# A change to a kernel

A Trainium2 kernel in raw Bass. Each change is traced through the code before it is run; then its result is given, and at the end why.

## The inputs

From the reference program:

~~~python
D_MODEL = 1024
BATCH = 1
SEQ = 1024
DEPTH = 1
N_MIXERS = 4
EPS = 1e-6
SB_HEADS = 16
SB_HEAD_DIM = D_MODEL // SB_HEADS
SB_WIDTH = SB_HEADS * SB_HEAD_DIM
SB_BLOCK = 128
HG_HEAD_DIM = 128
HG_WIDTH = D_MODEL
HG_HEADS = HG_WIDTH // HG_HEAD_DIM
HG_CHUNK = 64
M2_WIDTH = 2 * D_MODEL
M2_HEAD_DIM = 64
M2_HEADS = M2_WIDTH // M2_HEAD_DIM
M2_GROUPS = 8
M2_STATE = 128
M2_CONV = 4
M2_CHUNK = 128
M2_CONV_DIM = M2_WIDTH + 2 * M2_GROUPS * M2_STATE
M2_IN = M2_WIDTH + M2_CONV_DIM + M2_HEADS
RET_HEADS = 4
RET_QK_DIM = D_MODEL // RET_HEADS
RET_V_WIDTH = 2 * D_MODEL
RET_V_DIM = RET_V_WIDTH // RET_HEADS
RET_CHUNK = 128
RET_ROT_BASE = 10000.0
RET_IN = 2 * D_MODEL + 2 * RET_V_WIDTH
kernel_name = "hybrid_interleaved_sb_hgrn2_ssd_retention"
F32 = jnp.float32
_drawn_inputs = setup_inputs
def setup_inputs(seed: int = 0) -> dict:
    key = jax.random.key(seed)
    ks = jax.random.split(key, 24)
    nA, nB, nC, nD = (_layers_of(m) for m in range(N_MIXERS))
    def w(k, shape, fan_in):
        return jax.random.normal(k, shape, F32) * (fan_in ** -0.5)
    def gain(k, shape):
        return 1.0 + 0.02 * jax.random.normal(k, shape, F32)
    dt0 = jnp.exp(jax.random.uniform(ks[12], (nC, M2_HEADS), F32, math.log(1e-3), math.log(1e-1)))
    return {
        "x": jax.random.normal(ks[0], (BATCH, SEQ, D_MODEL), F32),
        "norm_g": gain(ks[1], (DEPTH, D_MODEL)),
        "sb_w_in": w(ks[2], (nA, D_MODEL, 4 * SB_WIDTH), D_MODEL),
        "sb_w_out": w(ks[3], (nA, SB_WIDTH, D_MODEL), SB_WIDTH),
        "hg_w_in": w(ks[4], (nB, D_MODEL, 4 * HG_WIDTH), D_MODEL),
        "hg_lb_logits": 0.5 * jax.random.normal(ks[5], (DEPTH, HG_WIDTH), F32),
        "hg_norm_g": gain(ks[6], (nB, HG_WIDTH)),
        "hg_w_out": w(ks[7], (nB, HG_WIDTH, D_MODEL), HG_WIDTH),
        "m2_w_in": w(ks[8], (nC, D_MODEL, M2_IN), D_MODEL),
        "m2_conv_w": w(ks[9], (nC, M2_CONV, M2_CONV_DIM), M2_CONV),
        "m2_conv_b": 0.02 * jax.random.normal(ks[10], (nC, M2_CONV_DIM), F32),
        "m2_dt_bias": dt0 + jnp.log(-jnp.expm1(-dt0)),
        "m2_a_log": jnp.log(jax.random.uniform(ks[13], (nC, M2_HEADS), F32, 1.0, 16.0)),
        "m2_d": gain(ks[14], (nC, M2_HEADS)),
        "m2_norm_g": gain(ks[15], (nC, M2_WIDTH)),
        "m2_w_out": w(ks[16], (nC, M2_WIDTH, D_MODEL), M2_WIDTH),
        "ret_w_in": w(ks[17], (nD, D_MODEL, RET_IN), D_MODEL),
        "ret_w_out": w(ks[18], (nD, RET_V_WIDTH, D_MODEL), RET_V_WIDTH),
        "final_g": gain(ks[19], (D_MODEL,)),
    }
def setup_inputs(seed=0):
    import zlib
    import numpy as np
    out = dict(_drawn_inputs(seed))
    spreads = {}
    factors = {'norm_g': 4.656, 'final_g': 2.838}
    for name, (base, spread) in spreads.items():
        noise = np.random.default_rng([zlib.crc32(name.encode()), seed]).standard_normal(out[name].shape)
        drawn = base * np.exp(spread * noise) if base else spread * noise
        out[name] = __import__('jax').numpy.asarray(drawn.astype(out[name].dtype))
    for name, factor in factors.items():
        out[name] = (out[name] * factor).astype(out[name].dtype)
    return out
~~~

## The kernel

This version passes the check below. Parts that the changes do not touch are left out, as marked.

~~~python
from contextlib import ExitStack
import concourse.bass as bass
from concourse import mybir
ALU = mybir.AluOpType
ACT = mybir.ActivationFunctionType
F32 = mybir.dt.float32
F32R = mybir.dt.float32r
U8 = mybir.dt.uint8
P = 128
D = 1024
S = 1024
HEADS = 16
HD = D // HEADS
PAIRS = HEADS // 2
KB = D // P
HALF = 512
GQ = HALF // P
SLOTS = 16
EPS = 1e-6
SCALE = HD ** -0.5
UNITS0 = 3
# ... lines 22 to 28 left out
        hh, grp = ((1, 1), (0, 0), (0, 1), (1, 0))[s // 4]
        blocks = (2 * (s % 4), 2 * (s % 4) + 1) if grp else (s % 4,)
# ... lines 31 to 36 left out
STEADY, LAST = plan(True), plan(False)
FIRST_SKIPS = 8
def t_base(p):
    if isinstance(p, int) and p == PAIRS:
        return t_base(PAIRS - 1) + T_PER_PAIR - 2
    return T_PER_PAIR * p + (2 - FIRST_SKIPS)
def av_base(p):
    return AV_PER_PAIR * p - FIRST_SKIPS
def is_last(p):
    return isinstance(p, int) and p == PAIRS - 1
def is_tail(p):
    return isinstance(p, int) and p == PAIRS
def is_first(p):
    return isinstance(p, int) and p == 0
def wait(eng, sem, value):
    if not isinstance(value, int) or value > 0:
        eng.wait_ge(sem, value)
# ... lines 54 to 71 left out
def evac_at(p, s):
# ... lines 73 to 77 left out
    if is_last(p):
        return ("g", s // 4 - 1, 2 * UNITS0 + 8 * p + s // 4 - 1) if s in (4, 8) else None
    return kind_of(p, s - 1), ((s - 1) % 4) // 2, number
def gate_at(p, s):
    evac = evac_at(p, s)
    if not evac or evac[0] != "g":
# ... lines 84 to 92 stand in the diff
EARLY = [(n, b) for n in [*range(PARTIAL_TILES), *ORDER[:BANKS]] for b in range(PAIRS - 1)]
EARLY_BY_SLOT = {(PAIRS - 1, s): n for s, n in zip(range(8, 16), (2, 2, 2, 1, 4, 3, 3, 3))}
EARLY_BY_SLOT |= {(PAIRS, s): 4 for s in range(5)}
X_COUNT = [sum(ORDER[m] >= PARTIAL_TILES for m in range(at % 4, at + 1, 4)) for at in range(2 * KB)]
PARTIAL_SLOTS = (11, 13)
WO_RING = 4
WO_BY_SLOT = {5: (0,), 6: (1,), 7: (2,), 8: (3,), 9: (4, 5), 10: (6,), 12: (7,)}
# ... lines 100 to 106 stand in the diff
        def sb(name, shape, dt=F32):
            return ctx.enter_context(nc.sbuf_tensor(name, shape, dt))
        def ps(name, shape, dt=F32):
            return ctx.enter_context(nc.psum_tensor(name, shape, dt))
# ... lines 111 to 119 stand in the diff
        stage = sb("stage", [P, 2, HALF])
        gate = sb("gate", [P, S])
        oT = sb("oT", [P, S])
        o_split = sb("o_split", [P, 2, HALF], F32R)
        ident = sb("ident", [P, P])
        restart = sb("restart", [P, S], U8)
        g_col = sb("g_col", [P, KB])
        ssq = sb("ssq", [P, 2 * KB])
        rstd = sb("rstd", [P, KB])
        mean_sq = sb("mean_sq", [P, KB])
        newton = sb("newton", [P, KB])
        eps_col = sb("eps_col", [P, 1])
# ... lines 132 to 155 stand in the diff
        x_squared = sem("x_squared")
# ... lines 157 to 165 stand in the diff
        w_hi = sem("w_hi")
        w_ready = sem("w_ready")
        proj_done = sem("proj_done")
        stage_ready = sem("stage_ready")
        qk_hi = sem("qk_hi")
        qk_split = sem("qk_split")
        gate_sig = sem("gate_sig")
        gate_ready = sem("gate_ready")
# ... lines 174 to 179 left out
        t_done = sem("t_done")
# ... lines 181 to 199 left out
        ssq_summed = sem("ssq_summed")
# ... lines 201 to 203 left out
        fg_loaded = sem("fg_loaded")
        out_ready = sem("out_ready")
# ... lines 206 to 212 stand in the diff
            eng.wait_ge(av_done, AV_PER_PAIR * (PAIRS - 1 + n // KB))
        def wo_lo_part(engine, n):
# ... lines 215 to 221 stand in the diff
            return [stage[:, 0, :], stage[:, 1, :]] if b % 2 else [oT[:, 0:HALF], oT[:, HALF:S]]
        def split_of(p, half):
            if is_tail(p):
# ... lines 225 to 232 stand in the diff
            with eng.Fori(0, (PAIRS - 2) // 2) as two:
                for odd in range(2):
# ... lines 235 to 241 left out
        def _(sp):
            wo_v = w_out.rearrange("(b p) n -> b p n", p=P)
            def load_w(n, half, buf, columns):
                wait(sp, w_ready, n - 1)
                sp.dma_start(w_raw[:, buf, :], w_in[bass.ds(columns, 1), half, :, :]
                             .rearrange("a p n -> (a p) n")).then_inc(w_loaded[buf], 16)
            def swap_k(p, par):
                sp.wait_ge(qk_split, 4 * p + 2)
                wait(sp, z_ready, SLOTS * p - SLOTS)
                for hh in range(2):
                    for to in range(2):
# ... lines 253 to 265 stand in the diff
            swap_k(0, 0)
            def slot(p, par, s):
                if s % 4 < 2 and not (isinstance(p, int) and p >= PAIRS - 1):
                    m = s // 4
                    columns = p + (2 * KB + 1, 1, 3 * KB, KB + 2)[m]
                    load_w(2 * (UNITS0 + 1 + m) + 8 * p + s % 4, s % 4, s % 4, columns)
# ... lines 272 to 321 left out
            for n in range(PARTIAL_TILES):
                sp.wait_ge(gate_ready, 2 * PAIRS - 1 + n)
                sp.dma_start(stage[:, n, :], x[n * P:(n + 1) * P, 0:HALF]).then_inc(xs_loaded[n], 16)
            sp.wait_ge(proj_done, 2 * UNITS0 + 8 * (PAIRS - 1) + 2)
            for b in range(PAIRS - 1):
                load_o(1, b)
            def load_x(n):
                wait(sp, y_sum, n - 3)
                if n == 0:
                    sp.wait_ge(t_done, t_base(PAIRS))
# ... lines 332 to 338 stand in the diff
            sp.wait_ge(a_ready, SLOTS * PAIRS)
            sp.dma_start(rest[:, 1, 0:S], final_g.rearrange("(a n) -> a n", a=1).to_broadcast([P, S])
# ... lines 341 to 350 left out
        def _(pe):
            def project(ring, bank, half, b):
                for n, (wl, hl) in enumerate(((0, 0), (0, 1), (1, 0))):
                    mm = nc.tensor.matmul(bank[:, :], w_split[:, ring, wl, b, :],
                                          hT[:, hl, b, half * HALF:(half + 1) * HALF],
                                          start=(b == 0 and n == 0), stop=(b == KB - 1 and n == 2))
                return mm
            def transpose_v(t_index, t_bank, half_index, buf):
                pe.wait_ge(stage_ready, half_index + 1)
                wait(pe, t_lo, t_index - 1)
                for b in range(GQ):
# ... lines 362 to 396 stand in the diff
                at = ORDER.index(n)
                partial = n < PARTIAL_TILES and b < PAIRS - 1
                last = PAIRS - 2 if partial else KB - 1
                first = PAIRS - 1 if n < PARTIAL_TILES and not partial else 0
                if n == 0 and partial or n == ORDER[0] and b == KB - 1 or n == KB:
                    pe.wait_ge(wo_ready, n // KB * KB + b + 1)
                if n in (0, GQ) and b < PAIRS - 1:
                    pe.wait_ge(o_loaded[n // GQ][b], 32)
# ... lines 405 to 419 left out
                if partial and b == last:
                    mm.then_inc(partial_done, 1)
                return mm
            def scores(p, par, s):
                hh, i = s // 8, s % 8
                width = P * (i + 1)
                if s == 0:
# ... lines 427 to 433 stand in the diff
                    c0, c1 = max(c, first), min(c + HALF, first + max(width, 2 * P))
                    for swapped in (False, True):
                        mm = nc.tensor.matmul(z[:, c0:c1], q, k_of(par, hh, swapped)[:, c0 - first:c1 - first],
                                              start=not swapped, stop=swapped)
                mm.then_inc(z_ready, 1)
            def project_part(p, s):
                half, b0, b1 = proj_part(p, s)
                unit = 0 if is_last(p) else s // 4
# ... lines 442 to 448 stand in the diff
                    mm.then_inc(proj_done, 1)
            def slot(p, par, s):
                q_late = is_first(p) and s == 0
# ... lines 452 to 464 left out
                for t, av, ahh, grp, j in av_at(p, s):
# ... lines 466 to 471 left out
                    for hl in range(2):
# ... lines 473 to 477 left out
                        mm = nc.tensor.matmul(o_ps[:, c:HALF], v_of(apar)[:, j, 2 * ahh:2 * ahh + 2, :]
                                              .rearrange("p x d -> p (x d)"), moving,
                                              start=(j == 0 and hl == 0),
                                              stop=(j == GQ * (grp + 1) - 1 and hl == 1))
                    mm.then_inc(av_done, 1)
                for t, av, thh, grp, j in units_at(p, s):
                    wait(pe, t_lo, t_base(p) + t - 1)
                    if j == 0:
# ... lines 486 to 492 stand in the diff
                project_out(*early.pop(0))
            for n in ORDER:
                for b in range(PAIRS - 1 if n in [*ORDER[:BANKS], *range(PARTIAL_TILES)] else 0, KB):
                    mm = project_out(n, b)
# ... lines 497 to 567 stand in the diff
                nc.scalar.activation(w_split[:, ring, 0, 4 * part:4 * part + 4, :],
                                     w_raw[:, part, :].rearrange("p (b n) -> p b n", b=4), ACT.Copy
                                     ).then_inc(w_hi, 1)
            act.wait_ge(w_hi, 2 * UNITS0 + 2)
            def slot(p, par, s):
# ... lines 573 to 592 stand in the diff
                    wait(act, o_gated, number - 1)
                    nc.scalar.activation(gate[:, half * HALF:(half + 1) * HALF], stage[:, half, :],
                                         ACT.Sigmoid).then_inc(gate_sig, 1)
                if s % 4 == 1 and av_at(p, s - 1) and (not is_tail(p) or s < 9):
                    _, av, ohh, grp, _ = av_at(p, s - 1)[-1]
                    act.wait_ge(av_done, av_base(p) + av + 1)
                    if ohh == 0:
                        wait(act, o_lo, 2 * p - 1 + grp)
# ... lines 601 to 604 left out
                for t, av, _, grp, j in (units_at(p, s - 1) if s else av_at(p, 0)):
# ... lines 606 to 609 left out
                    nc.scalar.activation(to, t_ps[t % 2][:, rel * P:HALF], ACT.Copy).then_inc(t_hi, 1)
                if s in (2, 6) and not is_first(p):
                    half = s // 4
                    act.wait_ge(o_gated, 2 * p - 1 + half)
                    if not is_tail(p):
                        wait(act, o_stored, 64 * (p - 1) + 32 * half)
                    nc.scalar.activation(split_of(p, half)[0], oT[:, half * HALF:(half + 1) * HALF],
                                         ACT.Copy).then_inc(o_hi, 1)
# ... lines 618 to 629 stand in the diff
                    v_hi(1 - par, s // 8, t_base(p) + t, t % 2)
                if s % 4 in (1, 2) and not is_last(p):
                    split_hi_w((UNITS0 + 1 + s // 4) % 2, s % 4 - 1, UNITS0 + 4 * p + s // 4 + 1)
                if is_last(p):
# ... lines 634 to 638 left out
            for at, n in enumerate(ORDER):
                act.wait_ge(y_sum, at + 1)
                wait(act, y_squared, at)
                nc.scalar.activation(rest[:, 0, 0:HALF], y_of(n), ACT.Square, accum_out=ssq[:, n:n + 1]
# ... lines 643 to 649 stand in the diff
                                         ).then_inc(out_ready_act, 1)
                    act.wait_ge(out_ready_act, b + 1)
                    act.dma_start(out[b * P:(b + 1) * P, 0:HALF], out_of(b)[0]).then_inc(stored[b % 2], 16)
                    if b < KB - 1:
                        act.wait_ge(out_ready, b + 1)
                        act.dma_start(out[b * P:(b + 1) * P, HALF:S], out_of(b)[1]).then_inc(stored[b % 2], 16)
# ... lines 656 to 658 left out
        def _(dve):
# ... lines 660 to 668 stand in the diff
                dve.wait_ge(rstd_ready, 5 * n + 1)
                nc.vector.tensor_tensor(t, r, r, ALU.mult).then_inc(rstd_ready, 1)
                dve.wait_ge(rstd_ready, 5 * n + 2)
                nc.vector.tensor_tensor(t, t, m, ALU.mult).then_inc(rstd_ready, 1)
                dve.wait_ge(rstd_ready, 5 * n + 3)
                nc.vector.tensor_scalar(t, t, -0.5, 1.5, ALU.mult, ALU.add).then_inc(rstd_ready, 1)
                dve.wait_ge(rstd_ready, 5 * n + 4)
# ... lines 676 to 732 stand in the diff
                for hh in range(2):
                    rows = slice(HD * hh, HD * hh + HD)
                    other = slice(HD - HD * hh, 2 * HD - HD * hh)
                    to = q_of(par, hh) if kind == "q" else k_of(par, hh, False)
                    last = nc.vector.tensor_tensor(to[other, cols], stage[rows, buf, :],
                                                   to[rows, cols].bitcast(F32), ALU.subtract)
                last.then_inc(qk_split, 1)
            def v_lo(par, half, t_index, t_bank):
                dve.wait_ge(t_hi, t_index + 1)
                blocks = slice(GQ * half, GQ * half + GQ)
                nc.vector.tensor_tensor(v_of(par)[:, blocks, 1:3, :],
# ... lines 744 to 764 stand in the diff
            def slot(p, par, s):
# ... lines 766 to 771 stand in the diff
                    half, number = gate_at(p, s)
                    dve.wait_ge(gate_sig, number + 1)
                    cols = slice(half * HALF, (half + 1) * HALF)
                    nc.vector.tensor_tensor(gate[:, cols], stage[:, half, :], gate[:, cols], ALU.mult
                                            ).then_inc(gate_ready, 1)
                if s % 4 == 1 and av_at(p, s - 1) and (not is_tail(p) or s < 9):
                    _, _, ohh, grp, _ = av_at(p, s - 1)[-1]
# ... lines 779 to 826 left out
            for at, n in enumerate(ORDER):
# ... lines 828 to 830 left out
                if n >= KB:
                    if b == 0:
                        dve.wait_ge(fg_loaded, 16)
                    wait(dve, stored[b % 2], 32 * (b // 2))
                    dve.wait_ge(y_sum, at)
                    weigh(b, 0)
                dve.wait_ge(y_done, at + 1)
                if n < PARTIAL_TILES:
# ... lines 839 to 845 stand in the diff
                                        ).then_inc(y_sum, 1)
                if n < KB:
                    continue
                dve.wait_ge(y_sum, at + 1)
                weigh(b, 1)
                dve.wait_ge(y_squared, n + 1)
# ... lines 852 to 864 stand in the diff
                                    pattern=[[-1, P]], channel_multiplier=1).then_inc(consts_ready, 1)
            nc.gpsimd.memset(restart[:, 0:S - P], 0)
            pool.wait_ge(consts_ready, 2)
            nc.gpsimd.tensor_copy(restart[:, S - P:S], ident[:, :]).then_inc(restart_ready, 1)
            def lo_w(n, ring, part):
                pool.wait_ge(w_hi, n + 1)
# ... lines 871 to 877 stand in the diff
                    half = s // 4
                    pool.wait_ge(o_summed, 4 * p - 1 + half)
                    pool.wait_ge(gate_ready, 2 * p - 1 + half)
                    cols = slice(half * HALF, (half + 1) * HALF)
                    nc.gpsimd.tensor_tensor(oT[:, cols], oT[:, cols], gate[:, cols], ALU.mult
                                            ).then_inc(o_gated, 1)
                if is_tail(p):
# ... lines 885 to 891 stand in the diff
                pool.wait_ge(scan_done, SLOTS * p + s + 1)
                nc.gpsimd.tensor_tensor(a, a, rest[:, s % 2, S + 1 - width:S + 1], ALU.mult
                                        ).then_inc(a_ready, 1)
                if s % 2 and not is_last(p):
                    part = s % 4 // 2
# ... lines 897 to 901 left out
def kernel(**inputs):
    import numpy as _np
    import concourse.bacc as _bacc
    from concourse.bass_utils import run_bass_kernel_spmd as _run
# ... lines 906 to 911 stand in the diff
        "w_out": inputs["sb_w_out"].reshape(D, D),
        "final_g": inputs["final_g"].reshape(D),
    }
# ... lines 915 to 920 stand in the diff
~~~

## The check

Each version is built for the chip and then run in the instruction-level simulator with its race detector on. The run must end, and the outputs must be finite and agree with the reference within bounds. A version can fail by a data race, a semaphore race, a deadlock, NaN or inf, wrong values, a read of memory that it has not written, or a refusal by the build. The simulator fills memory that was never written with NaN and refuses most reads of bytes that still belong to an earlier tile. The race detector takes semaphore waits and drains, with what follows from them, as order. Queue order serves between TensorE's matmuls and transposes, except in the row-tile case below; on another engine it does not order a compute instruction's write after an earlier compute instruction's read, whatever the distance. It also counts as data races, when nothing orders them, two engines on one PSUM bank and 32-partition quadrant, reads included; two matmuls from different row tiles of one tiling mode into one bank and quadrant; and two Pool instructions in which different Q7 cores both read or both write the same 16 partitions, the cores being counted from each operand's start partition. A wait on an engine's compute instruction covers its earlier compute instructions. Most reads of SBUF or PSUM bytes last written under another tensor's name are refused, padding included.

## Change 1, to the kernel above

~~~diff
--- before.py
+++ after.py
@@ -84,9 +84,8 @@
         return None
     return evac[1], 2 * p - 1 if s == 0 else 2 * p + evac[1]
 PROLOGUE = (("k", 0), ("v", 0), ("k", 1), ("v", 1), ("q", 0), ("q", 1))
-X_ACT, X_DVE = (3, 6, 7), (0, 1, 2, 4, 5)
-X_SCALED = [(1, X_ACT.index(b) + 1) if b in X_ACT else (0, X_DVE.index(b) + 1) for b in range(KB)]
-WARM_UP = 34
+HI_THEN_SQUARES = (0, 0, 1, 0, 1, 0, 1, 4, 0, 1, 0, 1, 0, 1, 0, 1)
+WARM_UP = 12
 BANKS = 5
 PARTIAL_TILES = 2
 ORDER = [*range(PARTIAL_TILES, KB), *range(PARTIAL_TILES), *range(KB, 2 * KB)]
@@ -100,7 +99,7 @@
 WO_BY_TILE = {0: (0, 1), 1: (2,), 2: (3,), 3: (4,), 4: (5,), 5: (6, 7)}
 def z_offset(i):
     return 2 * P if P * (i + 1) == HALF + P else 0
-def stick_breaking_layer(nc, x, norm_g, w_in, w_out, final_g, out):
+def stick_breaking_layer(nc, x, x_t, norm_g, w_in, w_out, final_g, out):
     o_hi_dram = nc.dram_tensor("o_hi_scratch", [PAIRS, P, S], F32).ap()
     o_lo_dram = nc.dram_tensor("o_lo_scratch", [PAIRS, P, S], F32).ap()
     with ExitStack() as ctx:
@@ -111,9 +110,13 @@
         def sem(name):
             return ctx.enter_context(nc.semaphore(name))
         hT = sb("hT", [P, 2, KB, S], F32R)
-        arena = sb("arena", [P, 2, 4, 2 * S], F32R)
+        with nc.sbuf_tensor("x_cols", [P, 2, KB, HALF], F32) as x_cols:
+            pass
+        arena = [sb("arena1", [P, 4, 2 * S], F32R), sb("arena0", [P, 4, 2 * S], F32R)][::-1]
         w_raw = sb("w_raw", [P, 2, HALF])
-        a_g = [sb("a_group0", [P, GQ, HALF]), sb("a_group1", [P, GQ, S])]
+        a_tri = sb("a_tri", [P, P * KB * (KB + 1) // 2])
+        token_scale = sb("token_scale", [P, S])
+        ones = sb("ones", [P, 1])
         rest = sb("rest", [P, 2, S + 1])
         aT = sb("aT", [P, 2, 2, HALF], F32R)
         aT_pad = sb("aT_pad", [P, 2, 2 * P], F32R)
@@ -132,24 +135,27 @@
         with nc.sbuf_tensor("w_split", [P, 2, 2, KB, P], F32R) as w_split:
             pass
         wo_raw = sb("wo_raw", [P, WO_RING, HALF])
-        x_blocks = ([a_g[1][:, b, :] for b in range(4)]
-                    + [a_g[0][:, 2 * b:2 * b + 2, :].rearrange("p a n -> p (a n)") for b in range(2)]
-                    + [rest[:, b, 0:S] for b in range(2)])
+        def a_of(i):
+            return a_tri[:, P * i * (i + 1) // 2:P * (i + 1) * (i + 2) // 2]
+        def x_raw(n):
+            return x_cols[:, n // KB, n % KB, :]
+        squares = [oT[:, 0:HALF], oT[:, HALF:S], gate[:, 0:HALF], gate[:, HALF:S]]
         def q_of(par, hh):
-            return arena[:, par, 0, hh * S:(hh + 1) * S]
+            return arena[par][:, 0, hh * S:(hh + 1) * S]
         def k_of(par, hh, swapped):
-            return arena[:, par, 2 if swapped else 1, hh * S:(hh + 1) * S]
+            return arena[par][:, 2 if swapped else 1, hh * S:(hh + 1) * S]
         def v_of(par):
-            return arena[:, par, 3, :].rearrange("p (b x d) -> p b x d", b=KB, x=4)
+            return arena[par][:, 3, :].rearrange("p (b x d) -> p b x d", b=KB, x=4)
         def w_out_of(half, hl):
-            return arena[:, half, 2 * hl:2 * hl + 2, :].rearrange("p a (b n) -> p (a b) n", n=HALF)
+            return arena[half][:, 2 * hl:2 * hl + 2, :].rearrange("p a (b n) -> p (a b) n", n=HALF)
         z_ps = [ps(f"z_ps{b}", [P, S]) for b in range(2)]
         t_ps = [ps(f"t_ps{b}", [P, HALF]) for b in range(2)]
         proj_ps = ps("proj_ps", [P, HALF])
         o_ps = ps("o_ps", [P, HALF])
         z_banks = [z[:, c:c + HALF] for z in z_ps for c in (0, HALF)]
         y_banks = [proj_ps] + z_banks
-        x_loaded = [sem(f"x_loaded{b}") for b in range(KB)]
+        first_banks = [proj_ps, o_ps] + z_banks
+        x_loaded = [sem(f"x_loaded{n}") for n in range(2 * KB)]
         g_loaded = sem("g_loaded")
         consts_ready = sem("consts_ready")
         restart_ready = sem("restart_ready")
@@ -157,9 +163,11 @@
         mean_ready = sem("mean_ready")
         root_ready = sem("root_ready")
         rstd_ready = sem("rstd_ready")
-        x_scaled = sem("x_scaled")
-        x_scaled_act = sem("x_scaled_act")
-        xt_done = sem("xt_done")
+        squares_added = sem("squares_added")
+        ssq_done = sem("ssq_done")
+        scale_done = sem("scale_done")
+        scale_ready = sem("scale_ready")
+        eps_ready = sem("eps_ready")
         xt_hi = sem("xt_hi")
         xt_lo = sem("xt_lo")
         w_loaded = [sem(f"w_loaded{b}") for b in range(2)]
@@ -206,7 +214,6 @@
         out_ready_act = sem("out_ready_act")
         stored = [sem(f"stored{b}") for b in range(2)]
         table_loaded = sem("table_loaded")
-        x_squared_dve = sem("x_squared_dve")
         block = ctx.enter_context(nc.Block())
         def wait_wo(eng, n):
             eng.wait_ge(wo_loaded[n % WO_RING], 16 * (n // WO_RING + 1))
@@ -215,7 +222,8 @@
             engine.tensor_tensor(w_out_of(n // KB, 1)[:, n % KB, :], wo_raw[:, n % WO_RING, :],
                                  w_out_of(n // KB, 0)[:, n % KB, :].bitcast(F32), ALU.subtract
                                  ).then_inc(wo_ready, 1)
-        y_half = a_g[1][:, :, :].rearrange("p a (b n) -> p (a b) n", b=2)
+        y_half = a_tri[:, 0:KB * HALF].rearrange("p (b n) -> p b n", b=KB)
+        x_rest = [w_raw[:, 0, :], w_raw[:, 1, :], o_split[:, 0, :].bitcast(F32), o_split[:, 1, :].bitcast(F32)]
         def y_of(n):
             return y_half[:, n, :] if n < KB else gate[:, (n % 2) * HALF:(n % 2 + 1) * HALF]
         def out_of(b):
@@ -225,8 +233,9 @@
                 cols = slice(half * HALF, (half + 1) * HALF)
                 return hT[:, 0, PAIRS - 1, cols], hT[:, 1, PAIRS - 1, cols]
             return o_split[:, 0, :], o_split[:, 1, :]
-        def load_x_block(eng, b):
-            eng.dma_start(x_blocks[b], x[b * P:(b + 1) * P, :]).then_inc(x_loaded[b], 16)
+        def load_x_block(eng, n):
+            half, b = n // KB, n % KB
+            eng.dma_start(x_raw(n), x_t[b, :, half * HALF:(half + 1) * HALF]).then_inc(x_loaded[n], 16)
         def over_pairs(eng, slot, last_slot=6):
             for s in range(SLOTS):
                 slot(0, 0, s)
@@ -253,13 +262,14 @@
                         sp.dma_start(k_of(par, hh, True)[HD * to:HD * to + HD, :].bitcast(F32),
                                      k_of(par, hh, False)[HD * (1 - to):HD * (1 - to) + HD, :].bitcast(F32)
                                      ).then_inc(k_swapped, 16)
-            for b in (1, 3):
-                load_x_block(sp, b)
             kinds = (1, 2, 0)
             for n in range(2 * UNITS0):
                 load_w(n, n % 2, n % 2, kinds[n // 2] * KB)
-                if n == 1:
-                    for b in (5, 7):
+                if n < 2:
+                    for b in range(4 * n + 1, 4 * n + 5, 2):
+                        load_x_block(sp, b)
+                if n == 3:
+                    for b in range(KB, 2 * KB):
                         load_x_block(sp, b)
             for half in range(2):
                 load_w(2 * UNITS0 + half, half, half, KB + 1)
@@ -332,7 +342,7 @@
                 if ORDER[n] < PARTIAL_TILES:
                     return
                 b, nh = ORDER[n] % KB, ORDER[n] // KB
-                sp.dma_start(a_g[0][:, n % 4, :], x[b * P:(b + 1) * P, nh * HALF:(nh + 1) * HALF]
+                sp.dma_start(x_rest[n % 4], x[b * P:(b + 1) * P, nh * HALF:(nh + 1) * HALF]
                              ).then_inc(xr_loaded[n % 4], 16)
             for n in range(KB, KB + WO_RING):
                 load_wo(n)
@@ -362,35 +372,40 @@
                     last = nc.tensor.transpose(t_ps[t_bank][:, b * P:(b + 1) * P],
                                                stage[:, buf, b * P:(b + 1) * P], ident[:, :])
                 last.then_inc(t_done, 1)
-            def transpose_x(n):
-                half, b = n // KB, n % KB
-                wait(pe, xt_lo, n - 3)
-                for i in range(4):
-                    scaled, count = X_SCALED[4 * half + i]
-                    pe.wait_ge((x_scaled, x_scaled_act)[scaled], count)
-                    last = nc.tensor.transpose(z_banks[n % 4][:, i * P:(i + 1) * P],
-                                               x_blocks[4 * half + i][:, b * P:(b + 1) * P], ident[:, :])
-                last.then_inc(xt_done, 1)
+            def sum_squares(half):
+                pe.wait_ge(squares_added, (KB - 1) * (half + 1))
+                for i in range(GQ):
+                    last = nc.tensor.matmul(t_ps[half][:, i:i + 1], rest[:, half, i * P:(i + 1) * P], ones[:, :],
+                                            start=True, stop=True)
+                last.then_inc(ssq_done, 1)
+            def spread_scale(half):
+                pe.wait_ge(rstd_ready, 5 * half + 5)
+                for i in range(GQ):
+                    b = GQ * half + i
+                    last = nc.tensor.transpose(t_ps[half][:, i * P:(i + 1) * P],
+                                               rstd[:, b:b + 1].to_broadcast([P, P]), ident[:, :])
+                last.then_inc(scale_done, 1)
             pe.wait_ge(consts_ready, 2)
-            pe.wait_ge(x_squared, 1)
             for n in range(WARM_UP):
                 nc.tensor.transpose(z_banks[0][:, 0:P], ident[:, :], ident[:, :])
-            for n in range(4):
-                transpose_x(n)
             for h, (kind, half) in enumerate(PROLOGUE):
                 unit = "kvq".index(kind)
-                wait(pe, stage_ready, h - 1)
+                if h == 4:
+                    transpose_v(0, 0, 1, 1)
                 for b in range(KB):
                     pe.wait_ge(xt_lo, KB * half + b + 1)
                     pe.wait_ge(w_ready, 2 * unit + b // 4 + 1)
-                    mm = project(unit % 2, (proj_ps, o_ps)[h % 2], half, b)
-                    if h == 0 and b < 4:
-                        transpose_x(b + 4)
-                    if h == 1:
-                        transpose_x(KB + b)
+                    mm = project(unit % 2, first_banks[h], half, b)
+                    if b == 3 and h == 2:
+                        spread_scale(0)
+                    if b == 3 and h == 3:
+                        sum_squares(1)
                 mm.then_inc(proj_done, 1)
-                if h in (2, 4):
-                    transpose_v(h // 2 - 1, h // 2 - 1, h - 1, 1)
+                if h == 1:
+                    sum_squares(0)
+                if h == 3:
+                    spread_scale(1)
+            transpose_v(1, 1, 3, 1)
             early = list(EARLY)
             def project_out(n, b):
                 nh, tokens = n // KB, slice((n % KB) * P, (n % KB + 1) * P)
@@ -427,7 +442,7 @@
                     pe.wait_ge(qk_split, 4 * p + 4)
                     pe.wait_ge(k_swapped, 64 * p + 64)
                     if is_first(p):
-                        pe.wait_ge(xt_lo, 2 * KB)
+                        pe.wait_ge(stage_ready, 2 * UNITS0)
                 wait(pe, beta_ready, SLOTS * p + s - 1)
                 z, q, first = z_ps[s % 2], q_of(par, hh)[:, i * P:(i + 1) * P], z_offset(i)
                 for c in range(0, first + width, HALF):
@@ -442,7 +457,7 @@
                 if half == 0:
                     pe.wait_ge(w_ready, 2 * UNITS0 + 8 * p + 2 * unit + b0 // 4 + 1)
                 if b0 == 0:
-                    pe.wait_ge(stage_ready, 2 * UNITS0 + 8 * p + 2 * unit + half - (is_first(p) and s == 0))
+                    pe.wait_ge(stage_ready, 1 if is_first(p) and s == 0 else 2 * UNITS0 + 8 * p + 2 * unit + half)
                 for b in range(b0, b1 + 1):
                     mm = project((UNITS0 + unit) % 2, proj_ps, half, b)
                 if b1 == KB - 1:
@@ -486,7 +501,7 @@
                         pe.wait_ge(a_ready, SLOTS * p + (0 if s < 4 else 4 * (s // 4)))
                     for i2 in range(max(0, j - GQ * grp), GQ):
                         last = nc.tensor.transpose(t_ps[t % 2][:, i2 * P:(i2 + 1) * P],
-                                                   a_g[grp][:, i2, j * P:(j + 1) * P], ident[:, :])
+                                                   a_of(GQ * grp + i2)[:, j * P:(j + 1) * P], ident[:, :])
                     last.then_inc(t_done, 1)
             over_pairs(pe, slot, 4)
             while early:
@@ -497,71 +512,64 @@
                 mm.then_inc(y_done, 1)
         @block.scalar
         def _(act):
+            act.dma_start(g_col[:, :], norm_g).then_inc(g_loaded, 16)
             for b in range(0, KB, 2):
                 load_x_block(act, b)
-            act.wait_ge(consts_ready, 2)
-            def root(cols, ready, count):
+            act.wait_ge(eps_ready, 1)
+            def root(cols, sums, ready, count):
                 act.wait_ge(ready, count)
-                nc.scalar.activation(rstd[:, cols], ssq[:, cols], ACT.Sqrt, scale=1.0 / D,
+                nc.scalar.activation(rstd[:, cols], sums, ACT.Sqrt, scale=1.0 / D,
                                      bias=eps_col[:, :]).then_inc(root_ready, 1)
             nc.scalar.activation(newton[:, 0:1], eps_col[:, :], ACT.Sqrt).then_inc(table_loaded, 1)
-            def square_x(n, b):
-                act.wait_ge(x_loaded[b], 16)
-                wait(act, x_squared, n)
-                nc.scalar.activation(oT[:, :], x_blocks[b], ACT.Square,
-                                     accum_out=ssq[:, b:b + 1]).then_inc(x_squared, 1)
+            def square_x(n):
+                act.wait_ge(x_loaded[n], 16)
+                if n >= 4:
+                    half, b = (n - 4) // KB, (n - 4) % KB
+                    act.wait_ge(squares_added, (KB - 1) * half + max(b, 1))
+                nc.scalar.activation(squares[n % 4], x_raw(n), ACT.Square).then_inc(x_squared, 1)
             def hi_x(n):
                 half, b = n // KB, n % KB
-                act.wait_ge(xt_done, n + 1)
-                nc.scalar.activation(hT[:, 0, b, half * HALF:(half + 1) * HALF], z_banks[n % 4][:, :],
+                act.wait_ge(x_loaded[n], 16)
+                nc.scalar.activation(hT[:, 0, b, half * HALF:(half + 1) * HALF], x_raw(n),
                                      ACT.Copy, scale=g_col[:, b:b + 1]).then_inc(xt_hi, 1)
-            square_x(0, 0)
-            square_x(1, 2)
-            act.wait_ge(x_squared_dve, 2)
-            root(slice(0, 4), x_squared, 2)
-            square_x(2, 4)
-            def scale_x(blocks):
-                for b in blocks:
-                    nc.scalar.activation(x_blocks[b], x_blocks[b], ACT.Copy, scale=rstd[:, b:b + 1]
-                                         ).then_inc(x_scaled_act, 1)
-            act.wait_ge(rstd_ready, 5)
-            scale_x(X_ACT[:1])
+            def scale_half(half):
+                act.wait_ge(scale_done, half + 1)
+                nc.scalar.activation(token_scale[:, half * HALF:(half + 1) * HALF], t_ps[half][:, :], ACT.Copy
+                                     ).then_inc(scale_ready, 1)
             act.wait_ge(g_loaded, 16)
-            for n in range(KB):
+            squared = 0
+            for n in range(2 * KB):
                 hi_x(n)
-                if n in (3, 4):
-                    square_x(n, n + 3)
-                if n == 5:
-                    act.wait_ge(x_squared_dve, 3)
-                    root(slice(4, 8), x_squared, 5)
-            act.wait_ge(rstd_ready, 10)
-            scale_x(X_ACT[1:])
+                for _ in range(HI_THEN_SQUARES[n]):
+                    square_x(squared)
+                    squared += 1
+                if n == KB + 4:
+                    root(slice(0, GQ), t_ps[0][:, 0:GQ], ssq_done, 1)
+            scale_half(0)
+            while squared < 2 * KB:
+                square_x(squared)
+                squared += 1
             def v_hi(par, half, t_index, t_bank):
                 act.wait_ge(t_done, t_index + 1)
                 nc.scalar.activation(v_of(par)[:, GQ * half:GQ * half + GQ, 0:4:3, :],
                                      t_ps[t_bank][:, :].rearrange("p (b x d) -> p b x d", b=GQ, x=2),
                                      ACT.Copy).then_inc(t_hi, 1)
-            def to_stage(bank, h, buf):
-                act.wait_ge(proj_done, h + 1)
-                nc.scalar.activation(stage[:, buf, :], bank[:, :], ACT.Copy).then_inc(stage_ready, 1)
-            for h, (kind, half) in enumerate(PROLOGUE):
-                if h in (2, 4):
-                    act.wait_ge(qk_split, h // 2)
-                if h in (3, 5):
-                    act.wait_ge(t_done, h // 2)
-                to_stage((proj_ps, o_ps)[h % 2], h, h % 2)
-                if h == 0:
-                    for n in range(KB, 2 * KB):
-                        hi_x(n)
-                if h in (3, 5):
-                    v_hi(0, h // 2 - 1, h // 2 - 1, h // 2 - 1)
-            def heads_hi(kind, par, half):
+            def heads_hi(kind, par, half, buf):
                 cols = slice(half * HALF, (half + 1) * HALF)
                 for hh in range(2):
                     rows = slice(HD * hh, HD * hh + HD)
                     to = q_of(par, hh) if kind == "q" else k_of(par, hh, False)
-                    last = nc.scalar.activation(to[rows, cols], stage[rows, half, :], ACT.Copy)
+                    last = nc.scalar.activation(to[rows, cols], stage[rows, buf, :], ACT.Copy)
                 last.then_inc(qk_hi, 1)
+            for h, (kind, half) in enumerate(PROLOGUE):
+                if kind in "kq":
+                    act.wait_ge(stage_ready, h + 1)
+                    heads_hi(kind, 0, half, 0 if kind == "k" else half)
+                if h == 0:
+                    root(slice(GQ, KB), t_ps[1][:, 0:GQ], ssq_done, 2)
+                    scale_half(1)
+                if h in (3, 5):
+                    v_hi(0, h // 2 - 1, h // 2 - 1, h // 2 - 1)
             def split_hi_w(ring, part, unit):
                 act.wait_ge(proj_done, 2 * unit - 2)
                 act.wait_ge(w_loaded[part], 16 * unit + 16)
@@ -573,20 +581,9 @@
                 evac = evac_at(p, s)
                 if evac:
                     kind, half, h = evac
-                    if kind == "g" and (s == 0 or not is_last(p)):
-                        act.wait_ge(qk_split, 4 * p + (4 if s == 0 else 7 + half))
-                    elif kind == "v":
-                        act.wait_ge(qk_split, 4 * p + 5 + half)
-                    elif kind == "q":
-                        act.wait_ge(t_done, t_base(p) + STEADY[8 if half else 6][0] + 1)
-                    elif is_first(p):
-                        act.wait_ge(qk_split, 3 + half)
-                    else:
-                        act.wait_ge(gate_ready, 2 * p - 1 + half)
-                    to_stage(proj_ps, h, half)
                     if kind in "kq":
                         act.wait_ge(stage_ready, h + 1)
-                        heads_hi(kind, 1 - par, half)
+                        heads_hi(kind, 1 - par, half, half)
                 if gate_at(p, s):
                     half, number = gate_at(p, s)
                     act.wait_ge(stage_ready, evac[2] + 1)
@@ -618,12 +615,12 @@
                 if is_tail(p):
                     return
                 hh, i = s // 8, s % 8
-                width, grp, first = P * (i + 1), i // GQ, z_offset(i)
+                width, first = P * (i + 1), z_offset(i)
                 act.wait_ge(z_ready, SLOTS * p + s + 1)
                 wait(act, a_ready, SLOTS * p + s - 1)
                 nc.scalar.activation(rest[:, s % 2, S - width:S], z_ps[s % 2][:, first:first + width], ACT.Sigmoid,
                                      scale=-SCALE).then_inc(rest_ready, 1)
-                nc.scalar.activation(a_g[grp][:, i % GQ, 0:width], z_ps[s % 2][:, first:first + width], ACT.Sigmoid,
+                nc.scalar.activation(a_of(i), z_ps[s % 2][:, first:first + width], ACT.Sigmoid,
                                      scale=SCALE).then_inc(beta_ready, 1)
                 if v_t_at(p, s) is not None:
                     t = v_t_at(p, s)
@@ -643,7 +640,7 @@
                                      ).then_inc(y_squared, 1)
                 if n >= KB:
                     b = n - KB
-                    root(slice(b, b + 1), ssq_summed, b + 1)
+                    root(slice(b, b + 1), ssq[:, b:b + 1], ssq_summed, b + 1)
                     act.wait_ge(y_weighted, 2 * b + 1)
                     act.wait_ge(rstd_ready, 5 * (b + 3))
                     nc.scalar.activation(out_of(b)[0], out_of(b)[0], ACT.Copy, scale=rstd[:, b:b + 1]
@@ -660,9 +657,9 @@
             def split_hi_w(ring, part):
                 nc.vector.tensor_copy(w_split[:, ring, 0, 4 * part:4 * part + 4, :],
                                       w_raw[:, part, :].rearrange("p (b n) -> p b n", b=4)).then_inc(w_hi, 1)
-            def rsqrt(cols, n):
+            def rsqrt(cols, sums, n):
                 r, m, t = rstd[:, cols], mean_sq[:, cols], newton[:, cols]
-                nc.vector.tensor_scalar(m, ssq[:, cols], 1.0 / D, EPS, ALU.mult, ALU.add).then_inc(mean_ready, 1)
+                nc.vector.tensor_scalar(m, sums, 1.0 / D, EPS, ALU.mult, ALU.add).then_inc(mean_ready, 1)
                 dve.wait_ge(root_ready, n + 1)
                 nc.vector.reciprocal(r, r).then_inc(rstd_ready, 1)
                 dve.wait_ge(mean_ready, n + 1)
@@ -676,57 +673,19 @@
                 nc.vector.tensor_tensor(r, r, t, ALU.mult).then_inc(rstd_ready, 1)
                 dve.wait_ge(rstd_ready, 5 * n + 5)
             nc.vector.memset(aT_pad[:, :, 0:P].bitcast(F32), 0.0)
-            nc.vector.memset(eps_col[:, :], EPS)
+            nc.vector.memset(eps_col[:, :], EPS).then_inc(eps_ready, 1)
+            nc.vector.memset(ones[:, :], 1.0)
             nc.vector.memset(rest[:, :, S:S + 1], 0.0).then_inc(consts_ready, 1)
-            def square_x(n, b):
-                dve.wait_ge(x_loaded[b], 16)
-                wait(dve, x_squared_dve, n)
-                nc.vector.tensor_tensor_reduce(gate[:, :], x_blocks[b], x_blocks[b], 1.0, 0.0, ALU.mult, ALU.add,
-                                               ssq[:, b:b + 1]).then_inc(x_squared_dve, 1)
-            def scale_x(blocks):
-                for b in blocks:
-                    nc.vector.tensor_scalar(x_blocks[b], x_blocks[b], rstd[:, b:b + 1], None,
-                                            ALU.mult).then_inc(x_scaled, 1)
             def lo_x(n):
                 half, b = n // KB, n % KB
                 cols = slice(half * HALF, (half + 1) * HALF)
                 dve.wait_ge(xt_hi, n + 1)
-                nc.vector.scalar_tensor_tensor(hT[:, 1, b, cols], z_banks[n % 4][:, :], g_col[:, b:b + 1],
+                nc.vector.scalar_tensor_tensor(hT[:, 1, b, cols], x_raw(n), g_col[:, b:b + 1],
                                                hT[:, 0, b, cols].bitcast(F32), ALU.mult, ALU.subtract
                                                ).then_inc(xt_lo, 1)
             def next_w(n):
                 dve.wait_ge(w_loaded[n % 2], 16 * (n // 2 + 1))
                 split_hi_w((n // 2) % 2, n % 2)
-            square_x(0, 1)
-            square_x(1, 3)
-            dve.wait_ge(table_loaded, 1)
-            dve.wait_ge(x_squared_dve, 2)
-            dve.wait_ge(x_squared, 2)
-            rsqrt(slice(0, 4), 0)
-            scale_x(X_DVE[:3])
-            next_w(0)
-            next_w(1)
-            dve.wait_ge(g_loaded, 16)
-            for n in range(KB):
-                lo_x(n)
-                if n == 2:
-                    square_x(2, 5)
-                    next_w(2)
-                if n == 3:
-                    next_w(3)
-                if n == 6:
-                    dve.wait_ge(x_squared, 5)
-                    dve.wait_ge(x_squared_dve, 3)
-                    rsqrt(slice(4, 8), 1)
-            scale_x(X_DVE[3:])
-            def heads_hi(kind, par, half, h, buf):
-                dve.wait_ge(stage_ready, h + 1)
-                cols = slice(half * HALF, (half + 1) * HALF)
-                for hh in range(2):
-                    rows = slice(HD * hh, HD * hh + HD)
-                    to = q_of(par, hh) if kind == "q" else k_of(par, hh, False)
-                    last = nc.vector.tensor_copy(to[rows, cols], stage[rows, buf, :])
-                last.then_inc(qk_hi, 1)
             def heads_lo(kind, par, half, buf, count):
                 dve.wait_ge(qk_hi, count)
                 cols = slice(half * HALF, (half + 1) * HALF)
@@ -744,21 +703,53 @@
                                         t_ps[t_bank][:, :].rearrange("p (b x d) -> p b x d", b=GQ, x=2),
                                         v_of(par)[:, blocks, 0:4:3, :].bitcast(F32), ALU.subtract
                                         ).then_inc(t_lo, 1)
+            def lo_w(n):
+                dve.wait_ge(w_hi, n + 1)
+                to, part = w_split[:, (n // 2) % 2, :, 4 * (n % 2):4 * (n % 2) + 4, :], n % 2
+                nc.vector.tensor_tensor(to[:, 1], w_raw[:, part, :].rearrange("p (b n) -> p b n", b=4),
+                                        to[:, 0].bitcast(F32), ALU.subtract).then_inc(w_ready, 1)
+            def to_stage(bank, h, half, buf):
+                dve.wait_ge(proj_done, h + 1)
+                nc.vector.tensor_tensor(stage[:, buf, :], bank[:, :], token_scale[:, half * HALF:(half + 1) * HALF],
+                                        ALU.mult).then_inc(stage_ready, 1)
+            def split_w(n):
+                next_w(n)
+                lo_w(n)
+            dve.wait_ge(g_loaded, 16)
+            split_w(0)
+            for n in range(KB):
+                lo_x(n)
+                if n == 2:
+                    split_w(1)
+            split_w(2)
+            split_w(3)
             for n in range(KB, 2 * KB):
+                if n == KB + 5:
+                    dve.wait_ge(table_loaded, 1)
+                    dve.wait_ge(ssq_done, 1)
+                    rsqrt(slice(0, GQ), t_ps[0][:, 0:GQ], 0)
                 lo_x(n)
-                if n == KB + 2:
-                    heads_hi("k", 0, 0, 0, 0)
-                    heads_lo("k", 0, 0, 0, 1)
             for h, (kind, half) in enumerate(PROLOGUE):
-                if h in (2, 4, 5):
-                    heads_hi(kind, 0, half, h, h % 2)
-                    heads_lo(kind, 0, half, h % 2, {2: 2, 4: 3, 5: 4}[h])
+                dve.wait_ge(scale_ready, half + 1)
+                if h in (2, 4):
+                    dve.wait_ge(qk_split, h // 2)
+                if h in (3, 5):
+                    dve.wait_ge(t_done, h // 2)
+                to_stage(first_banks[h], h, half, h % 2)
+                if kind in "kq":
+                    heads_lo(kind, 0, half, h % 2, {0: 1, 2: 2, 4: 3, 5: 4}[h])
+                if h == 1:
+                    for n in (4, 5):
+                        dve.wait_ge(proj_done, 3)
+                        next_w(n)
+                    dve.wait_ge(ssq_done, 2)
+                    rsqrt(slice(GQ, KB), t_ps[1][:, 0:GQ], 1)
+                if h == 3:
+                    for n in (6, 7):
+                        dve.wait_ge(proj_done, 4)
+                        next_w(n)
                 if h in (3, 5):
                     v_lo(0, h // 2 - 1, h // 2 - 1, h // 2 - 1)
-                if h in (2, 3):
-                    dve.wait_ge(proj_done, h + 1)
-                    next_w(2 * h)
-                    next_w(2 * h + 1)
             def wo_hi_part(n):
                 wait_wo(dve, n)
                 nc.vector.tensor_copy(w_out_of(n // KB, 0)[:, n % KB, :], wo_raw[:, n % WO_RING, :]).then_inc(wo_hi, 1)
@@ -766,6 +757,17 @@
                 evac = evac_at(p, s)
                 if evac:
                     kind, half, h = evac
+                    if kind == "g" and (s == 0 or not is_last(p)):
+                        dve.wait_ge(qk_split, 4 * p + (4 if s == 0 else 7 + half))
+                    elif kind == "v":
+                        dve.wait_ge(qk_split, 4 * p + 5 + half)
+                    elif kind == "q":
+                        dve.wait_ge(t_done, t_base(p) + STEADY[8 if half else 6][0] + 1)
+                    elif is_first(p):
+                        dve.wait_ge(qk_split, 3 + half)
+                    else:
+                        dve.wait_ge(gate_ready, 2 * p - 1 + half)
+                    to_stage(proj_ps, h, half, half)
                     if kind in "kq":
                         heads_lo(kind, 1 - par, half, half, 4 * p + 5 + half + (2 if kind == "q" else 0))
                 if gate_at(p, s):
@@ -839,7 +841,7 @@
                     addend = stage[:, n, :]
                 else:
                     dve.wait_ge(xr_loaded[at % 4], 16 * X_COUNT[at])
-                    addend = a_g[0][:, at % 4, :]
+                    addend = x_rest[at % 4]
                 if n >= KB:
                     wait(dve, y_squared, n - 1)
                 nc.vector.tensor_tensor(y_of(n), y_banks[at % BANKS][:, :], addend, ALU.add
@@ -852,13 +854,12 @@
                 nc.vector.tensor_tensor(ssq[:, b:b + 1], ssq[:, b:b + 1], ssq[:, n:n + 1], ALU.add
                                         ).then_inc(ssq_summed, 1)
                 dve.wait_ge(ssq_summed, b + 1)
-                rsqrt(slice(b, b + 1), 2 + b)
+                rsqrt(slice(b, b + 1), ssq[:, b:b + 1], 2 + b)
                 dve.wait_ge(y_weighted, 2 * b + 2)
                 nc.vector.tensor_scalar(out_of(b)[1], out_of(b)[1], rstd[:, b:b + 1], None,
                                         ALU.mult).then_inc(out_ready, 1)
         @block.gpsimd
         def _(pool):
-            pool.dma_start(g_col[:, :], norm_g).then_inc(g_loaded, 16)
             nc.gpsimd.memset(ident[:, :], 0.0).then_inc(zeros_ready, 1)
             pool.wait_ge(zeros_ready, 1)
             nc.gpsimd.affine_select(out=ident[:, :], in_=ident[:, :], compare_op=ALU.not_equal, fill=1.0, base=0,
@@ -871,7 +872,18 @@
                 to = w_split[:, ring, :, 4 * part:4 * part + 4, :]
                 nc.gpsimd.tensor_tensor(to[:, 1], w_raw[:, part, :].rearrange("p (b n) -> p b n", b=4),
                                         to[:, 0].bitcast(F32), ALU.subtract).then_inc(w_ready, 1)
-            for n in range(2 * UNITS0 + 2):
+            def add_square(half, b):
+                n = KB * half + b
+                pool.wait_ge(x_squared, n + 1)
+                total = rest[:, half, 0:HALF]
+                other = squares[(n - 1) % 4] if b == 1 else total
+                if b > 1:
+                    pool.wait_ge(squares_added, (KB - 1) * half + b - 1)
+                nc.gpsimd.tensor_tensor(total, other, squares[n % 4], ALU.add).then_inc(squares_added, 1)
+            for half in range(2):
+                for b in range(1, KB):
+                    add_square(half, b)
+            for n in range(4, 2 * UNITS0 + 2):
                 lo_w(n, (n // 2) % 2, n % 2)
             def slot(p, par, s):
                 if s in (1, 5) and not is_first(p):
@@ -885,7 +897,7 @@
                     return
                 i = s % 8
                 width = P * (i + 1)
-                a = a_g[i // GQ][:, i % GQ, 0:width]
+                a = a_of(i)
                 if is_first(p) and s == 0:
                     pool.wait_ge(consts_ready, 2)
                 pool.wait_ge(beta_ready, SLOTS * p + s + 1)
@@ -906,6 +918,7 @@
     nc = _bacc.Bacc("TRN2", target_bir_lowering=False, num_devices=1)
     arrays = {
         "x": inputs["x"].reshape(S, D),
+        "x_t": inputs["x"].reshape(S, D).T.reshape(KB, P, S),
         "norm_g": inputs["norm_g"].reshape(KB, P).T,
         "w_in": inputs["sb_w_in"].reshape(2, GQ, P, 4 * KB, P).transpose(3, 0, 2, 1, 4)
                                  .reshape(4 * KB, 2, P, HALF),
@@ -915,6 +928,6 @@
     arrays = {name: _np.ascontiguousarray(a) for name, a in arrays.items()}
     aps = {name: nc.dram_tensor(name, a.shape, F32, kind="ExternalInput").ap() for name, a in arrays.items()}
     out = nc.dram_tensor("out", [S, D], F32, kind="ExternalOutput").ap()
-    stick_breaking_layer(nc, aps["x"], aps["norm_g"], aps["w_in"], aps["w_out"], aps["final_g"], out)
+    stick_breaking_layer(nc, aps["x"], aps["x_t"], aps["norm_g"], aps["w_in"], aps["w_out"], aps["final_g"], out)
     r = _run(nc, [arrays], core_ids=[0])
     return r.results[0]["out"].reshape(1, S, D)
~~~

### Trace

1. Hunks in order.
   - Constants: `HI_THEN_SQUARES`, `WARM_UP = 12`; new argument `x_t`.
   - Allocation: `x_cols` shares space with `arena1`; the arena is split in two; `a_tri`, `token_scale` and `ones` are new.
   - Helpers: `a_of`, `x_raw`, `squares` (halves of `oT` and `gate`), `first_banks`.
   - Semaphores: `squares_added`, `ssq_done`, `scale_done`, `scale_ready`, `eps_ready`.
   - Tail: `y_half` moves to `a_tri`, `x_rest` to `w_raw` and `o_split`.
   - SP: x columns are loaded among the weights.
   - PE: `sum_squares` and `spread_scale` on `t_ps`; prologue projections go to six banks.
   - ACT: squares, `root(cols, sums, ...)`, `scale_half`, `heads_hi`.
   - DVE: `rsqrt(cols, sums, n)`, `to_stage` with the scale, `lo_w` for n 0 to 3.
   - Pool: `add_square`, and `lo_w` from n = 4.
   - Host: the `x_t` array.

2. Space. The old `a_g` took 8 + 16 = 24 KiB. `a_tri` is 128·36·4 = 18 KiB and `token_scale` 4 KiB, so the total shrinks. `x_cols` is 2·8·512·4 = 32 KiB and `arena1` is 4·2048·4 = 32 KiB, so the overlap is only with `arena1`. Its first writes are `heads_hi(kind, 1 - par, ...)` and `v_hi(1 - par, ...)` in pair 0. Both follow a DVE `stage_ready` increment that comes after the last `lo_x`. Closed for the reads of `x_cols` by `lo_x`.

3. Do the squares overwrite each other? `square_x(4)` waits for `squares_added` 1, and add b=1 reads `squares[0]` and `squares[1]`. `square_x(8)` waits 4, the add that reads square 4. `square_x(12)` gives half 1, b 0 and waits 7 + 1 = 8, the add of squares 8 and 9. `square_x(15)` waits 7 + 3 = 10, the add of 11. Each slot is read before reuse. Pool waits `x_squared` n+1 and its own previous sum, 7·half + b − 1. Closed by those counts.

4. Can the prologue deadlock? `HI_THEN_SQUARES` sums to 11. Squares 0 to 6 are done by n=7, square 7 at n=9, square 8 at n=11. `root` at n=12 needs `ssq_done` 1, which PE gives after h=1 with `squares_added` 7. PE h=0 and h=1 need `xt_lo` 8 and `w_ready` 4, both from DVE before its second `lo_x` loop. PE h=2 waits `rstd_ready` 5 at b=3, from the first `rsqrt`. ACT then runs `scale_half(0)` and squares 11 to 15, so `squares_added` reaches 14 for `sum_squares(1)` at h=3. DVE at h=1 waits `proj_done` 3, `ssq_done` 2 and `root_ready` 2; ACT gives the last after `stage_ready` 1. No cycle appears.

5. `w_ready` now has two incrementing engines. DVE gives counts 1 to 4. Pool's `lo_w(4)` waits `w_hi` 5, from DVE's `next_w(4)`, which follows `lo_w(3)`. The increments are ordered. `load_w(2)` waits 1 and `load_w(3)` waits 2, both met by DVE alone.

6. Who touches `t_ps[0]` after `sum_squares(0)`? PE writes columns 0 to 3 on 128 partitions and `last.then_inc(ssq_done, 1)` follows. Two engines then read them.
   - ACT, n = 12: `root(slice(0, GQ), t_ps[0][:, 0:GQ], ssq_done, 1)` waits for `ssq_done` 1 and reads `sums` from PSUM with Sqrt.
   - DVE, n = 13: it waits `table_loaded` 1 and `ssq_done` 1, then `nc.vector.tensor_scalar(m, sums, 1.0 / D, EPS, ...)` reads the same columns. Only after that does it execute `dve.wait_ge(root_ready, n + 1)`.

7. Is there another order between those reads? DVE has finished `lo_x(12)`, so it has seen `xt_hi` 13, posted by ACT's `hi_x(12)`. The ACT root is issued after `hi_x(12)`, so this does not cover it. `xt_hi` 14 would be posted after the root, but `lo_x(13)`, which waits for it, comes after `rsqrt`. `table_loaded` comes from an ACT instruction at the start. In the other direction, the root waits on nothing that DVE posts after its mean: `mean_ready` is waited on only by DVE. Both reads are released by the same `ssq_done` value, and nothing orders them.

8. Does a pair of reads matter? The Trainium skill's page "PSUM — Partial Sum Buffer" counts a ScalarE read against a VectorE read in one bank and quadrant as a collision with wrong data, even at the same bytes. The check counts it as well. Both accesses here cover all four quadrants of one bank. Previously `root` and the mean read `ssq` in SBUF, where simultaneous reads do not collide, so the late `root_ready` wait sufficed there.

9. The second half repeats it. ACT at h=0 reads `t_ps[1][:, 0:GQ]` after `ssq_done` 2. DVE at h=1 reads it after `ssq_done` 2 and before `root_ready` 2. DVE's latest knowledge of ACT is `qk_hi` 1, posted before the root. Also unordered.

10. Remaining `t_ps` uses. `spread_scale(0)` overwrites after `rstd_ready` 5, which follows both reads. `transpose_v(0, ...)` waits `stage_ready` 2, after DVE saw `scale_ready` 1, so ACT's copy is finished. `transpose_v(1, ...)` waits `stage_ready` 4, after `scale_ready` 2. Those close.

11. Tail. `y_of(n)` in `a_tri` is written after `y_done`, later on PE's queue than the transposes reading `a_tri`. `w_raw` is free after SP's `proj_done` wait. The release of `o_split` rests on `load_o`, whose waits are left out; no fault can be claimed there. The late `rsqrt` calls read `ssq` in SBUF, so the bank question does not return.

12. Weighing. Allocation, counts and progress hold in the printed lines. The ACT and DVE reads of `t_ps[0]`, then of `t_ps[1]`, are unordered on every schedule and share bank and quadrants. The first is met early in the prologue, before any output exists. The forecast is a data race by PSUM bank conflict.

Verdict before the run: it fails with a data race (chance of passing: 6 in 100).

### Result

The version failed with a data race.

~~~text
PsumBankConflict: PSUM bank conflict (core 0): Activation READ(t_ps0) and the earlier DVE READ(t_ps0) both use PSUM bank 4, partitions 0-31, and nothing orders them: the earlier instruction is DVE instruction #26 and engine Activation is only synchronized with DVE instructions through #20.
Prior Instruction I-4601 : DVE TensorScalarPtr wait:S[ssq_done]>=1 out=[dt.float32@mean_sq_set:[[8, 128], [1, 4]]] in=[dt.float32@t_ps0_set:[[512, 128], [1, 4]], 0.0009765625, 0.000001] op0=AluOpType.mult reverse0=False op1=AluOpType.add reverse1=False apply_transpose=False is_tensor_scalar_addr=False is_scalar_tensor_tensor=False is_tensor_tensor_scan=False negate_second_output=False  update:S[mean_ready]++1
Current Instruction I-3196 : ACT Activation wait:S[ssq_done]>=1 out=[dt.float32@rstd_set:[[8, 128], [1, 4]]] in=[dt.float32@t_ps0_set:[[512, 128], [1, 4]], dt.float32@eps_col_set:[[1, 128], [1, 1]], 0.0009765625, 0] func=ActivationFunctionType.Sqrt  update:S[root_ready]++1
~~~

## Trying a fix

Steps 6 and 7 found this: I-4601 is the DVE mean and I-3196 the ACT root, both released by `ssq_done` 1 on `t_ps[0]`, bank 4. Waiting for `root_ready` before the mean orders them, and mends step 9's `t_ps[1]` pair in the same line.

~~~diff
--- before.py
+++ after.py
@@ -660,6 +660,6 @@
             def rsqrt(cols, sums, n):
                 r, m, t = rstd[:, cols], mean_sq[:, cols], newton[:, cols]
+                dve.wait_ge(root_ready, n + 1)
                 nc.vector.tensor_scalar(m, sums, 1.0 / D, EPS, ALU.mult, ALU.add).then_inc(mean_ready, 1)
-                dve.wait_ge(root_ready, n + 1)
                 nc.vector.reciprocal(r, r).then_inc(rstd_ready, 1)
                 dve.wait_ge(mean_ready, n + 1)
~~~

The root posts `root_ready` on completion, so each DVE mean now reads after it, for both halves. No root waits for `mean_ready` or for a result of its own mean, so the moved wait adds no cycle; counts and space stay the same. The remaining risk is a second fault behind this early one, chiefly in the reused `o_split` and `w_raw`, whose release rests partly on left-out lines. Chance of passing: 77 in 100.

The patched version passed the check.

The run confirms that the moved wait closes the reported `t_ps[0]` conflict, and no second fault showed (the patched version was not run on a chip). Real order cures it, but in shared `rsqrt` it also binds the eight tail calls, giving up the overlap of their mean and root reads of `ssq` in SBUF. Waiting for `mean_ready` before ACT's two prologue roots is another place (not run).

## Why change 1 failed

The check forbids unordered accesses by two engines to one PSUM bank and quadrant, reads included. Before the change `ssq` lay in SBUF, where these two reads may coincide, so a wait after the mean was enough. The Trainium skill's "PSUM — Partial Sum Buffer" reports `PSUM_COLLISION` for such reads, mostly with wrong data, so on a chip the run could end with that error and wrong sums whenever they coincide (not run).

The trace in hindsight. Steps 6 to 8 decided it. Step 9's second pair on `t_ps[1]` has no message of its own (not run as a separate failure), but the patched version orders it as well. The pass also settles, for the simulator, the progress argument of step 4 and the doubt in step 11, which rested on left-out lines about the release of `o_split`.

To carry over. When a change moves an operand that two engines read from SBUF to PSUM, check that the reads themselves are ordered, since a wait placed after one of the reads does not order that read in a shared bank and quadrant.
